# A change to a kernel

A Trainium2 kernel in Tile for eight cores. Each change is traced through the code before it is run; then its result is given, and at the end why.

## The inputs

From the reference program:

~~~python
D_MODEL = 2048
BATCH = 1
SEQ = 256
DEPTH = 1
HEAD_DIM = 128
MIX_WIDTH = D_MODEL
N_HEADS_TOTAL = MIX_WIDTH // HEAD_DIM
N_HEADS_SB = N_HEADS_TOTAL // 2
N_HEADS_DIL = N_HEADS_TOTAL - N_HEADS_SB
SB_WIDTH = N_HEADS_SB * HEAD_DIM
DIL_WIDTH = N_HEADS_DIL * HEAD_DIM
IN_WIDTH = 3 * (SB_WIDTH + DIL_WIDTH)
IN_SPLITS = (SB_WIDTH, 2 * SB_WIDTH, 3 * SB_WIDTH, 3 * SB_WIDTH + DIL_WIDTH, 3 * SB_WIDTH + 2 * DIL_WIDTH)
D_FF = -(-8 * D_MODEL // (3 * 256)) * 256
PLI_DIM = 256
BLOCK = 128
DIL_GROUPS = ((128, 1), (512, 4), (2048, 16))
NUM_BUCKETS = 32
MAX_DISTANCE = 2048
RMS_EPS = 1e-6
kernel_name = "hybrid_stickbreak_dilated_sandwich_trunk"
_first_inputs = setup_float32
_narrow_inputs = setup_float32
~~~

The reference program's inputs, by name, type and shape, before any split over the cores:

~~~text
x: bfloat16 [1, 256, 2048]
p: bfloat16 [1, 1, 256, 256]
ln_mix_pre: bfloat16 [1, 2048]
w_in: bfloat16 [1, 2048, 6144]
ln_head: bfloat16 [1, 2048]
w_out: bfloat16 [1, 2048, 2048]
ln_mix_post: bfloat16 [1, 2048]
rel_bias: bfloat16 [32, 8]
ln_ffn_pre: bfloat16 [1, 2048]
w_gate_up: bfloat16 [1, 2048, 11264]
w_down: bfloat16 [1, 5632, 2048]
ln_ffn_post: bfloat16 [1, 2048]
ln_pli: bfloat16 [1, 2048]
w_pli_gate: bfloat16 [1, 2048, 2048]
w_pli_proj: bfloat16 [1, 256, 2048]
~~~

## The kernel

This version passes the check below.

~~~python
import math
import ml_dtypes
import numpy as np
import concourse.bass as bass
from concourse import mybir
BF = mybir.dt.bfloat16
F16 = mybir.dt.float16
F32 = mybir.dt.float32
ACT = mybir.ActivationFunctionType
ALU = mybir.AluOpType
AX = mybir.AxisListType
ENG = mybir.EngineType
CORES = ("core_a", "core_b", "hbm")
GROUPS = [list(range(8))]
P = 128
KT = 16
EPS = 1e-6
NEG = -1.0e30
HS = 2.0 ** -5
ZS = 1.0 / math.sqrt(128.0)
OUTSTANDING = 3
def input_shard_spec():
    return {
        "w_in": (None, None, "hbm"),
        "ln_head": (None, "hbm"),
        "w_out": (None, "hbm", None),
        "rel_bias": (None, ("core_a", "core_b")),
        "w_down": (None, CORES, None),
        "w_pli_gate": (None, None, CORES),
        "w_pli_proj": (None, None, CORES),
    }
def _bucket(d):
    if d < 16:
        return d
    v = 16 + int(np.float32(np.log(np.float32(d) / np.float32(16))) / np.float32(math.log(2048 / 16)) * np.float32(16))
    return min(v, 31)
def _tables():
    onehot = np.zeros((2, 34, 383), np.float32)
    lnc = np.full((2, 383), NEG, np.float32)
    for j in range(383):
        d = j - 127
        if d > 0:
            lnc[0, j] = 0.0
        if d < 0:
            continue
        c = int(d <= 128) + int(d % 4 == 0) + int(d % 16 == 0)
        onehot[1, _bucket(d), j] = 1.0
        if c:
            lnc[1, j] = math.log(c)
    hi = lnc.astype(ml_dtypes.bfloat16).astype(np.float32)
    onehot[:, 32] = hi
    onehot[:, 33] = lnc - hi
    i = np.arange(P)
    ident = np.eye(P, dtype=np.float32)
    tri = -(i[:, None] >= i[None, :]).astype(np.float32)
    f32 = np.zeros((2, P, 257), np.float32)
    f32[0, :, 0:P] = tri
    f32[0, :, P:2 * P] = -1.0
    f32[0, :, 256] = EPS
    bf = np.zeros((2, P, 2 * P), np.float32)
    bf[:, :, 0:P] = ident[::-1]
    bf[1, :, P:] = ident
    h16 = np.zeros((2, P, P), np.float32)
    h16[1] = math.sqrt(EPS)
    return (onehot.astype(ml_dtypes.bfloat16), f32, bf.astype(ml_dtypes.bfloat16), h16.astype(np.float16),
            ident.astype(ml_dtypes.bfloat16))
def kernel(tc, ins, outs):
    nc = tc.nc
    out = outs[0]
    onehot_np, f32_np, bf_np, h16_np, id_np = _tables()
    onehot_d = nc.inline_tensor(onehot_np, name="c_onehot")
    f32_d = nc.inline_tensor(f32_np, name="c_f32")
    bf_d = nc.inline_tensor(bf_np, name="c_bf")
    h16_d = nc.inline_tensor(h16_np, name="c_h16")
    id_d = nc.inline_tensor(id_np, name="c_id")
    order = tc.manual_schedule(engines={ENG.PE, ENG.Activation, ENG.DVE, ENG.Pool, ENG.SP})
    with (
        tc.sbuf_pool(name="w", bufs=1) as wp,
        tc.sbuf_pool(name="c", bufs=1) as cp,
        tc.sbuf_pool(name="a", bufs=1) as ap,
        tc.psum_pool(name="big", bufs=4) as pb,
        tc.psum_pool(name="sm", bufs=2) as psm,
        tc.psum_pool(name="pz", bufs=2) as pz,
        tc.tile_pool(name="dr", bufs=1, space=bass.MemoryType.DRAM) as dp,
    ):
        def pair(shape, dt, nm):
            return [ap.tile(shape, dt, name=f"{nm}{h}") for h in range(2)]
        ys = pair([P, 8, KT, 16], BF, "ys")
        yr = pair([P, 8, KT, 16], BF, "yr")
        hs = pair([P, KT, 16], BF, "hs")
        hr = pair([P, 8, KT, 16], BF, "hr")
        rs = pair([P, 16], F32, "rs")
        rr = pair([P, 8, 16], F32, "rr")
        zs = ys
        zr = pair([P, 8, KT, 16], BF, "zr")
        us = pair([P, KT, 16], BF, "us")
        ur = pair([P, 8, KT, 16], BF, "ur")
        qs = pair([P, 16], F32, "qs")
        qr = pair([P, 8, 16], F32, "qr")
        os_ = pair([P, 256], BF, "os")
        orr = pair([P, 8, 256], BF, "or")
        shared = [t[:] for t in (*yr, *hr, *rr, *zr, *ur, *qr, *orr)]
        with tc.collective(replica_groups=GROUPS, shared_outs=shared, sems=16) as cc, order:
            sems = iter(cc.sems)
            def allgather(dst, src, pat):
                s = next(sems)
                inc = cc.remote_dma_broadcast_einops(dst[:], src[:], remote_sem=s, repeat=pat)
                cc.wait_inc(s, inc, acquire=[dst[:]])
            def alltoall(dst, src):
                s = next(sems)
                inc = cc.remote_dma_broadcast_einops(
                    dst[:].rearrange("p r k t -> p r (k t)"), src[:].rearrange("p r k t -> p r (k t)"),
                    remote_sem=s, rearrange="R p S f -> S p R f")
                cc.wait_inc(s, inc, acquire=[dst[:]])
            pid = nc.sync.partition_id()
            pid_g = nc.gpsimd.partition_id()
            par = pid & 1
            in_range = "the core index is in range(8)"
            grp = nc.s_assert_within(pid >> 1, 0, 3, skip_runtime_bounds_check_because=in_range)
            par_g = pid_g & 1
            grp_g = nc.s_assert_within(pid_g >> 1, 0, 3, skip_runtime_bounds_check_because=in_range)
            epool = tc.sbuf_pool(name="e", bufs=1)
            ep = epool.__enter__()
            tpool = tc.sbuf_pool(name="te", bufs=2)
            tp = tpool.__enter__()
            bulk = []
            def after(d, e, why):
                tc.add_manual_dep(
                    d.ins, e.ins.name,
                    mybir.DependencyInfo(mybir.DependencyClass.Sync, mybir.DependencyReason.DATA), reason=why)
            def load(o, i, gate=None):
                d = nc.sync.dma_start(out=o, in_=i)
                if gate is not None:
                    after(d, gate, "bulk load behind a send")
                if len(bulk) >= OUTSTANDING:
                    after(d, bulk[-OUTSTANDING], "bulk loads leave room for exchanges")
                bulk.append(d)
            x = ins["x"]
            xt = [ep.tile([P, 2048], BF, name=f"xt{b}") for b in range(2)]
            cid = cp.tile([P, P], BF, name="cid")
            grow = cp.tile([P, P], BF, name="grow")
            nc.gpsimd.memset(grow[:], 0.0)
            relb = cp.tile([34, 2], BF, name="relb")
            nc.gpsimd.memset(relb[32:34, :], 1.0)
            onehot = cp.tile([34, 383], BF, name="onehot")
            nc.scalar.dma_start(out=cid[:], in_=id_d[:, :])
            load(xt[0][:], x[0, 0:P, :])
            identb = cid[:]
            gains = ["ln_mix_pre", "ln_mix_post", "ln_ffn_pre", "ln_ffn_post", "ln_pli"]
            nc.scalar.dma_start(out=relb[0:32, :], in_=ins["rel_bias"][:, :])
            nc.scalar.dma_start(out=grow[0:16, :], in_=ins[gains[0]][0].rearrange("(k p) -> k p", p=P))
            nc.sync.dma_start(out=onehot[:], in_=onehot_d[bass.ds(par, 1), :, :].rearrange("a p n -> (a p) n"))
            cbf = cp.tile([P, 2 * P], BF, name="cbf")
            flip = cbf[:, 0:P]
            identd = cbf[:, P:2 * P]
            nc.gpsimd.dma_start(out=cbf[:], in_=bf_d[bass.ds(par_g, 1), :, :].rearrange("a p n -> (a p) n"))
            ones_1 = cp.tile([P, P], BF, name="ones_1")
            nc.vector.memset(ones_1[:], 1.0)
            ones_h = cp.tile([P, P], BF, name="ones_h")
            nc.vector.memset(ones_h[:], 1.0 / 128)
            ones_d = cp.tile([P, P], BF, name="ones_d")
            nc.vector.memset(ones_d[:], 1.0 / 2048)
            epst = cp.tile([P, 1], F32, name="epst")
            nc.vector.memset(epst[:], EPS)
            lnhs = cp.tile([P, 1], F32, name="lnhs")
            nc.vector.memset(lnhs[:], math.log(HS))
            nc.scalar.preload_act_table_set("natural_log_exp_and_others")
            w_in = ins["w_in"][0].rearrange("(k p) n -> p k n", p=P)
            win = []
            for s in range(3):
                t = ep.tile([P, KT, 256], BF, name=f"win{s}")
                for k in range(2):
                    load(t[:, 8 * k:8 * k + 8, :], w_in[:, 8 * k:8 * k + 8, bass.ds(grp * 256 + s * 1024, 256)])
                win.append(t)
                if s == 0:
                    load(xt[1][:], x[0, P:2 * P, :])
            wout = []
            for s in range(2):
                t = wp.tile([P, 2048], BF, name=f"wout{s}")
                load(t[:], ins["w_out"][0, bass.ds(grp * 256 + s * P, P), :])
                wout.append(t)
            wgu = ins["w_gate_up"][0].rearrange("(k p) n -> p k n", p=P)
            gu_w = []
            for j, n in enumerate((256, 448)):
                gu_w.append((wp.tile([P, KT, n], BF, name=f"wg{j}"), wp.tile([P, KT, n], BF, name=f"wu{j}")))
            def load_gu(j, i, ks=range(4), gate=None):
                c0, n, nch = ((0, 256, 2), (256, 448, 4))[j]
                t = gu_w[j][i]
                st = KT // nch
                for k in ks:
                    if k < nch:
                        load(t[:, st * k:st * k + st, :],
                             wgu[:, st * k:st * k + st, bass.ds(pid * 704 + 5632 * i + c0, n)], gate=gate)
                        gate = None
            load_gu(0, 0)
            load_gu(0, 1)
            def small(shape, dt=F32):
                return psm.tile(shape, dt, name="sm")
            def big(shape, dt=F32):
                return pb.tile(shape, dt, name="big")
            def rsqrt(dst, src, scale=1.0, bias=0.0, eps=None):
                nc.scalar.activation(out=dst, in_=src, func=ACT.Ln, scale=scale, bias=epst[:] if eps is None else eps)
                nc.scalar.activation(out=dst, in_=dst, func=ACT.Exp, scale=-0.5, bias=bias)
            def bck(a, n):
                return a.unsqueeze(2).to_broadcast([P, a.shape[1], n])
            ssx = cp.tile([P, 2, 4], F32, name="ssx")
            rx = cp.tile([P, 2], F32, name="rx")
            dg = [cp.tile([P, 2, P], BF, name=f"dg{b}") for b in range(2)]
            hT = ep.tile([P, KT, 256], F16, name="hT")
            gT = cp.tile([P, P], F32, name="gT")
            gT0 = cp.tile([P, 16], F32, name="gT0")
            def gain(i):
                return gT[:, 16 * i:16 * i + 16]
            bvs = cp.tile([2, 2, 383], BF, name="bvs")
            bvd = dp.tile([2, 2, 512], BF, name="bvd")
            tT = cp.tile([P, 2, 2, 256], BF, name="tT")
            def keep_warm(n):
                ps = big([P, P])
                for i in range(n):
                    nc.tensor.matmul(ps[:], lhsT=ones_1[:], rhs=ones_1[:], start=True, stop=True)
            keep_warm(44)
            bv_ps = small([2, 383])
            nc.tensor.matmul(bv_ps[:], lhsT=relb[:], rhs=onehot[:], start=True, stop=True)
            keep_warm(14)
            junk = [ys[b][:].rearrange("p r k t -> p (r k t)") for b in range(2)]
            nc.scalar.activation(out=junk[0][:, 0:1024], in_=xt[0][:, 0:1024], func=ACT.Square, accum_out=ssx[:, 0, 0:1])
            nc.vector.scalar_tensor_tensor(out=junk[0][:, 1024:2048], in0=xt[0][:, 1024:2048], scalar=1.0,
                                           in1=xt[0][:, 1024:2048], op0=ALU.mult, op1=ALU.mult,
                                           accum_out=ssx[:, 0, 1:2])
            nc.vector.tensor_tensor(out=ssx[:, 0, 2:3], in0=ssx[:, 0, 0:1], in1=ssx[:, 0, 1:2], op=ALU.add)
            nc.scalar.copy(out=bvs[:, 0], in_=bv_ps[:])
            nc.vector.tensor_tensor(out=bvs[:, 1], in0=bv_ps[:], in1=bvs[:, 0], op=ALU.subtract)
            cf32 = cp.tile([P, 257], F32, name="cf32")
            nc.gpsimd.dma_start(out=cf32[:], in_=f32_d[bass.ds(par_g, 1), :, :].rearrange("a p n -> (a p) n"))
            for i, g in enumerate(gains):
                if i:
                    nc.gpsimd.dma_start(out=grow[16 * i:16 * i + 16, :], in_=ins[g][0].rearrange("(k p) -> k p", p=P))
            lnh = ins["ln_head"][0].rearrange("(c p) -> c p", p=P)
            nc.gpsimd.dma_start(out=grow[80:82, :], in_=lnh[bass.ds(grp_g * 2, 2), :])
            tri = cf32[:, 0:P]
            negones = cf32[:, P:2 * P]
            epsh = cf32[:, 256:257]
            ones_s = cp.tile([P, P], F16, name="ones_s")
            nc.gpsimd.dma_start(out=ones_s[:], in_=h16_d[bass.ds(par_g, 1), :, :].rearrange("a p n -> (a p) n"))
            rsqrt(rx[:, 0:1], ssx[:, 0, 2:3], scale=1.0 / 2048, bias=lnhs[:])
            nc.scalar.dma_start(out=bvd[:, :, 0:383], in_=bvs[:])
            gps = small([P, 16], BF)
            nc.tensor.transpose(gps[:], grow[0:16, :], cid[0:16, 0:16])
            nc.vector.tensor_copy(out=gT0[:], in_=gps[:])
            def diag(b):
                nc.vector.tensor_scalar(out=dg[b][:, 0], in0=identb, scalar1=rx[:, b:b + 1], scalar2=None, op0=ALU.mult)
                nc.vector.scalar_tensor_tensor(out=dg[b][:, 1], in0=identb, scalar=rx[:, b:b + 1], in1=dg[b][:, 0],
                                               op0=ALU.mult, op1=ALU.subtract)
            def transpose_x(b, j):
                ps = big([P, 4, P])
                for k in range(4):
                    kt = 4 * j + k
                    for i in range(2):
                        nc.tensor.matmul(ps[:, k, :], lhsT=xt[b][:, kt * P:(kt + 1) * P], rhs=dg[b][:, i],
                                         start=(i == 0), stop=(i == 1))
                if j != 1:
                    nc.vector.tensor_tensor(out=hT[:, 4 * j:4 * j + 4, b * P:(b + 1) * P], in0=ps[:],
                                            in1=bck(gT0[:, 4 * j:4 * j + 4], P), op=ALU.mult)
                else:
                    for k in range(4):
                        kt = 4 * j + k
                        nc.scalar.activation(out=hT[:, kt, b * P:(b + 1) * P], in_=ps[:, k, :], func=ACT.Copy,
                                             scale=gT0[:, kt:kt + 1])
            diag(0)
            for j in range(4):
                transpose_x(0, j)
            bsrc = bvd[0:2, 0:2, 0:256]
            for i in range(2):
                nc.scalar.dma_start(out=tT[:, :, i], in_=bass.AP(tensor=bsrc.tensor, offset=bsrc.offset + 1024 * i,
                                                                 ap=[[1, P], [512, 2], [1, 256]]))
            nc.scalar.activation(out=junk[1], in_=xt[1][:], func=ACT.Square, accum_out=ssx[:, 1, 2:3])
            rsqrt(rx[:, 1:2], ssx[:, 1, 2:3], scale=1.0 / 2048, bias=lnhs[:])
            diag(1)
            xo = ep.tile([32, 2048], BF, name="xo")
            for h in range(2):
                nc.gpsimd.dma_start(out=xo[16 * h:16 * h + 16, :], in_=x[0, bass.ds(pid_g * 16 + h * P, 16), :])
            pt = ep.tile([P, 2, 256], BF, name="pt")
            nc.gpsimd.dma_start(out=pt[:], in_=ins["p"][0, 0].rearrange("(b p) n -> p b n", p=P))
            wpp = wp.tile([P, 2, 256], BF, name="wpp")
            nc.gpsimd.dma_start(out=wpp[:], in_=ins["w_pli_proj"][0].rearrange("(k p) n -> p k n", p=P))
            qkT = [ap.tile([P, 2, 256], F16, name=f"qk{s}") for s in range(2)]
            vt = ap.tile([P, 2, 256], F16, name="vt")
            def proj_qk(s, h, c):
                ps = big([P, P])
                for kt in range(KT):
                    nc.tensor.matmul(ps[:], lhsT=win[s][:, kt, c * P:(c + 1) * P], rhs=hT[:, kt, h * P:(h + 1) * P],
                                     start=(kt == 0), stop=(kt == KT - 1))
                nc.scalar.activation(out=qkT[s][:, c, h * P:(h + 1) * P], in_=ps[:], func=ACT.Copy,
                                     scale=(ZS / HS if s == 0 else 1.0 / HS))
            def proj_v(h):
                ps = big([P, 256])
                for kt in range(KT):
                    nc.tensor.matmul(ps[:], lhsT=hT[:, kt, h * P:(h + 1) * P], rhs=win[2][:, kt, :],
                                     start=(kt == 0), stop=(kt == KT - 1))
                nc.vector.tensor_scalar(out=vt[:, h], in0=ps[:], scalar1=1.0 / HS, scalar2=None, op0=ALU.mult)
            st = {}
            def att_z(h):
                nb = h + 1
                z = pz.tile([P, 2, nb, P], F32, name="z")
                first = True
                for c in range(2):
                    q = qkT[0][:, c, h * P:(h + 1) * P]
                    for kb in range(nb):
                        off = (h - kb) * P
                        nc.tensor.matmul(z[:, c, kb], lhsT=qkT[1][:, c, kb * P:(kb + 1) * P], rhs=q, start=first,
                                         stop=False, skip_group_check=True)
                        first = False
                        for i in range(2):
                            nc.tensor.matmul(z[:, c, kb], lhsT=flip, rhs=tT[:, i, c, off:off + P], start=False,
                                             stop=(i == 1 and kb == nb - 1 and c == 1), skip_group_check=True)
                zq = pz.tile([P, 2, nb, P], F32, name="z")
                first = True
                for c in range(2):
                    nc.tensor.matmul(zq[:, c], lhsT=qkT[0][:, c, h * P:(h + 1) * P], rhs=qkT[1][:, c, 0:nb * P],
                                     start=first, stop=False, skip_group_check=True)
                    first = False
                    for kb in range(nb):
                        off = (h - kb) * P
                        for i in range(2):
                            nc.tensor.matmul(zq[:, c, kb], lhsT=tT[:, i, c, off:off + P], rhs=flip, start=False,
                                             stop=(i == 1 and kb == nb - 1 and c == 1), skip_group_check=True)
                az = tp.tile([P, 2, 2, P], F32, name="az")[:, :, 0:nb]
                nc.scalar.activation(out=az, in_=z[:], func=ACT.Abs)
                nc.scalar.activation(out=az, in_=az, func=ACT.Exp, scale=-1.0)
                nc.scalar.activation(out=az, in_=az, func=ACT.Ln, bias=1.0)
                mx = tp.tile([P, 2], F32, name="mx")
                nc.vector.tensor_reduce(out=mx[:], in_=zq[:].rearrange("p c k t -> p c (k t)"), axis=AX.X, op=ALU.max,
                                        negate=True)
                dm = tp.tile([P, 2, P], BF, name="dm")
                for c in range(2):
                    nc.vector.tensor_scalar(out=dm[:, c], in0=identd, scalar1=mx[:, c:c + 1], scalar2=None,
                                            op0=ALU.mult)
                sp = tp.tile([P, 2, 2, P], F32, name="sp")[:, :, 0:nb]
                nc.vector.scalar_tensor_tensor(out=sp, in0=z[:], scalar=0.0, in1=az, op0=ALU.max, op1=ALU.add)
                st[h] = z, sp, dm
            def att_tri(h, cs=(0, 1)):
                z, sp, dm = st[h]
                nb = h + 1
                for c in cs:
                    for kb in range(nb):
                        nc.tensor.matmul(z[:, c, kb], lhsT=ones_1[:], rhs=dm[:, c], start=False, stop=False,
                                         skip_group_check=True)
                for c in cs:
                    for kb in range(nb):
                        nc.tensor.matmul(z[:, c, kb], lhsT=tri, rhs=sp[:, c, kb], start=False,
                                         stop=(kb == nb - 1 and c == 1), skip_group_check=True)
                    if nb == 2:
                        nc.tensor.matmul(z[:, c, 0], lhsT=negones, rhs=sp[:, c, 1], start=False, stop=(c == 1),
                                         skip_group_check=True)
            def att_exp(h):
                z, sp, dm = st[h]
                nb = h + 1
                a = tp.tile([P, 2, 2, P], F16, name="asb")[:, :, 0:nb]
                nc.scalar.activation(out=a, in_=z[:], func=ACT.Exp)
                st[h] = a
            def att_pv(h):
                a = st[h]
                nb = h + 1
                o_ps = small([P, 2, 2, P])
                for c in range(2):
                    for kb in range(nb):
                        nc.tensor.matmul(o_ps[:, 0, c], lhsT=vt[:, kb, c * P:(c + 1) * P], rhs=a[:, c, kb],
                                         start=(kb == 0), stop=(kb == nb - 1))
                for kb in range(nb):
                    nc.tensor.matmul(o_ps[:, 1], lhsT=ones_s[:], rhs=a[:, :, kb], start=(kb == 0), stop=(kb == nb - 1))
                sq = tp.tile([P, 2, 2, P], BF, name="hsq")
                nc.scalar.activation(out=sq[:], in_=o_ps[:], func=ACT.Square)
                st[h] = o_ps, sq
            oT = [ap.tile([P, 2, P], BF, name=f"oT{h}") for h in range(2)]
            def att_norm(h):
                o_ps, sq = st[h]
                ms = small([P, 2, P])
                for i in range(2):
                    nc.tensor.matmul(ms[:], lhsT=ones_h[:], rhs=sq[:, i], start=(i == 0), stop=(i == 1))
                r = tp.tile([P, 2, P], F32, name="hr_")
                rsqrt(r[:], ms[:], eps=epsh)
                for c in range(2):
                    nc.vector.scalar_tensor_tensor(out=oT[h][:, c], in0=o_ps[:, 0, c], scalar=gT[:, 80 + c:81 + c],
                                                   in1=r[:, c], op0=ALU.mult, op1=ALU.mult)
            def out_proj(h):
                for j in range(4):
                    ps = big([P, 4, P])
                    for k in range(4):
                        kt = 4 * j + k
                        for s in range(2):
                            nc.tensor.matmul(ps[:, k, :], lhsT=wout[s][:, kt * P:(kt + 1) * P], rhs=oT[h][:, s],
                                             start=(s == 0), stop=(s == 1))
                    dst = ys[h][:, :, 4 * j:4 * j + 4, :].rearrange("p r k t -> p k r t")
                    src = ps[:].rearrange("p k (r t) -> p k r t", r=8)
                    if j % 2:
                        nc.scalar.copy(out=dst, in_=src)
                    else:
                        nc.vector.tensor_copy(out=dst, in_=src)
                alltoall(yr[h], ys[h])
                sent["y", h] = cc.last_trigger
            sent = {}
            x2 = [ap.tile([P, KT, 16], F32, name=f"x2_{h}") for h in range(2)]
            xoT = ap.tile([P, 2, KT, 16], F32, name="xoT")
            gg = cp.tile([P, KT], F32, name="gg")
            xg = ap.tile([P, 2, KT, 16], F32, name="xg")
            def gains_t():
                gps = small([P, P], BF)
                nc.tensor.transpose(gps[:], grow[:], identb)
                nc.vector.tensor_copy(out=gT[:], in_=gps[:])
            def residual():
                nc.vector.tensor_tensor(out=gg[:], in0=gain(1), in1=gain(2), op=ALU.mult)
                xo_ps = small([P, KT, 32], BF)
                for kt in range(KT):
                    nc.tensor.transpose(xo_ps[:, kt, :], xo[:, kt * P:(kt + 1) * P], cid[0:32, 0:32])
                nc.vector.tensor_copy(out=xoT[:].rearrange("p h k t -> p k h t"),
                                      in_=xo_ps[:].rearrange("p k (h t) -> p k h t", h=2))
                for h in range(2):
                    nc.gpsimd.tensor_tensor(out=xg[:, h], in0=xoT[:, h], in1=bck(gain(2), 16), op=ALU.mult)
            hp = ap.tile([P, 2, 256], F32, name="hp")
            def pli_proj():
                p_ps = small([P, 2, 2, P], BF)
                for b in range(2):
                    for k in range(2):
                        nc.tensor.transpose(p_ps[:, k, b, :], pt[:, b, k * P:(k + 1) * P], identb)
                pT_ = ap.tile([P, 2, 2, P], BF, name="pT")
                nc.vector.tensor_copy(out=pT_[:], in_=p_ps[:])
                for c in range(2):
                    ps = small([P, 256])
                    for k in range(2):
                        nc.tensor.matmul(ps[:], lhsT=wpp[:, k, c * P:(c + 1) * P],
                                         rhs=pT_[:, k].rearrange("p b t -> p (b t)"), start=(k == 0), stop=(k == 1))
                    nc.vector.tensor_copy(out=hp[:, c], in_=ps[:])
            def bcr(r):
                return r.unsqueeze(1).to_broadcast([P, KT, 16])
            def stat(src):
                sq = cpool_t([P, KT, 16], BF, "csq")
                nc.scalar.activation(out=sq[:], in_=src, func=ACT.Square)
                ms = small([P, 16])
                for kt in range(KT):
                    nc.tensor.matmul(ms[:], lhsT=ones_d[:], rhs=sq[:, kt, :], start=(kt == 0), stop=(kt == KT - 1))
                return ms
            ctp = tc.sbuf_pool(name="ct", bufs=2)
            ctp_ = ctp.__enter__()
            def cpool_t(shape, dt, nm):
                return ctp_.tile(shape, dt, name=nm)
            def fold(rv):
                ps = pz.tile([P, KT, 16], F32, name="z")
                for r_ in range(8):
                    nc.tensor.matmul(ps[:], lhsT=identb, rhs=rv[:, r_], start=(r_ == 0), stop=(r_ == 7))
                return ps
            ch = {}
            def chain1_fold(h):
                ps = fold(yr[h])
                sq = cpool_t([P, KT, 16], BF, "csq")
                nc.scalar.activation(out=sq[:], in_=ps[:], func=ACT.Square)
                yh = cpool_t([P, KT, 16], F32, "yh")
                nc.vector.tensor_tensor(out=yh[:], in0=ps[:], in1=bck(gg[:], 16), op=ALU.mult)
                yg = cpool_t([P, KT, 16], F32, "yg")
                nc.vector.tensor_tensor(out=yg[:], in0=ps[:], in1=bck(gain(1), 16), op=ALU.mult)
                ch[h] = sq, yh, yg
            def chain1_a(h):
                sq, yh, yg = ch[h]
                ms = small([P, 16])
                for kt in range(KT):
                    nc.tensor.matmul(ms[:], lhsT=ones_d[:], rhs=sq[:, kt, :], start=(kt == 0), stop=(kt == KT - 1))
                r = cpool_t([P, 16], F32, "cr")
                rsqrt(r[:], ms[:])
                nc.vector.tensor_tensor(out=yh[:], in0=yh[:], in1=bcr(r[:]), op=ALU.mult)
                nc.vector.tensor_tensor(out=hs[h][:], in0=yh[:], in1=xg[:, h], op=ALU.add)
                allgather(hr[h], hs[h], "R p k t -> S p R k t")
                sent["h", h] = cc.last_trigger
                nc.vector.tensor_tensor(out=yg[:], in0=yg[:], in1=bcr(r[:]), op=ALU.mult)
                nc.vector.tensor_tensor(out=x2[h][:], in0=yg[:], in1=xoT[:, h], op=ALU.add)
            def chain1_b(h):
                ms = stat(x2[h][:])
                rsqrt(rs[h][:], ms[:])
                allgather(rr[h], rs[h], "R p t -> S p R t")
            def chain2(h):
                ps, sq, yg = z_ps[h]
                ms = small([P, 16])
                for kt in range(KT):
                    nc.tensor.matmul(ms[:], lhsT=ones_d[:], rhs=sq[:, kt, :], start=(kt == 0), stop=(kt == KT - 1))
                r = cpool_t([P, 16], F32, "cr")
                rsqrt(r[:], ms[:])
                nc.vector.tensor_tensor(out=yg[:], in0=yg[:], in1=bcr(r[:]), op=ALU.mult)
                nc.vector.tensor_tensor(out=us[h][:], in0=yg[:], in1=x2[h][:], op=ALU.add)
                allgather(ur[h], us[h], "R p k t -> S p R k t")
            def chain2_b(h):
                ms = stat(us[h][:])
                rsqrt(qs[h][:], ms[:])
                allgather(qr[h], qs[h], "R p t -> S p R t")
            for c in range(2):
                proj_qk(0, 0, c)
            for c in range(2):
                proj_qk(1, 0, c)
            att_z(0)
            proj_v(0)
            att_tri(0)
            att_exp(0)
            gains_t()
            transpose_x(1, 0)
            transpose_x(1, 1)
            att_pv(0)
            transpose_x(1, 2)
            transpose_x(1, 3)
            att_norm(0)
            proj_qk(0, 1, 0)
            residual()
            out_proj(0)
            load_gu(1, 0, gate=sent["y", 0])
            proj_qk(0, 1, 1)
            proj_qk(1, 1, 0)
            pli_proj()
            proj_qk(1, 1, 1)
            chain1_fold(0)
            att_z(1)
            chain1_a(0)
            load_gu(1, 1, gate=sent["h", 0])
            proj_v(1)
            att_tri(1)
            att_exp(1)
            fT = [ap.tile([P, 6, P], BF, name=f"fT{h}") for h in range(2)]
            def ffn_mix():
                nc.scalar.copy(out=wmx[:, :, 0:64], in_=gu_w[1][0][:, :, 384:448])
                nc.vector.tensor_copy(out=wmx[:, :, 64:128], in_=gu_w[1][1][:, :, 384:448])
            def up_tiles(j):
                tg, tu = gu_w[min(j, 1)]
                if j < 2:
                    return [(tg, 0), (tg, P), (tu, 0), (tu, P)]
                return [(tg, 256), (tu, 256), (wmx, 0)]
            up_ps = {}
            def ffn_up(h, j, tiles=None):
                if (h, j) not in up_ps:
                    up_ps[h, j] = big([P, 4, P])
                ps = up_ps[h, j]
                for i, (t, c0) in enumerate(up_tiles(j)):
                    if tiles is not None and i not in tiles:
                        continue
                    for kt in range(KT):
                        nc.tensor.matmul(ps[:, i, :], lhsT=t[:, kt, c0:c0 + P], rhs=hr[h][:, :, kt, :],
                                         start=(kt == 0), stop=(kt == KT - 1))
                return ps
            def ffn_act(h, j, ps):
                r2 = rr[h][:].rearrange("p r t -> p (r t)")
                def act(gv, uv, dst, n, np_, up0):
                    def r2b(p0):
                        return r2[p0:p0 + np_].unsqueeze(1).to_broadcast([np_, n, P])
                    g1 = tp.tile([P, 2, P], F32, name="g1")[0:np_, 0:n]
                    nc.vector.tensor_tensor(out=g1, in0=gv, in1=r2b(0), op=ALU.mult)
                    s1 = tp.tile([P, 2, P], F32, name="s1")[0:np_, 0:n]
                    nc.scalar.activation(out=s1, in_=g1, func=ACT.Exp, scale=-1.0)
                    u1 = tp.tile([P, 2, P], F32, name="u1")[0:np_, 0:n]
                    nc.vector.tensor_tensor(out=u1, in0=uv, in1=r2b(up0), op=ALU.mult)
                    nc.vector.tensor_tensor(out=u1, in0=u1, in1=g1, op=ALU.mult)
                    nc.scalar.activation(out=s1, in_=s1, func=ACT.Ln, bias=1.0)
                    nc.scalar.activation(out=s1, in_=s1, func=ACT.Exp, scale=-1.0)
                    nc.vector.tensor_tensor(out=dst, in0=s1, in1=u1, op=ALU.mult)
                if j < 2:
                    act(ps[:, 0:2], ps[:, 2:4], fT[h][:, 2 * j:2 * j + 2, :], 2, P, 0)
                else:
                    act(ps[:, 0:1], ps[:, 1:2], fT[h][:, 4:5, :], 1, P, 0)
                    act(ps[0:64, 2:3], ps[64:128, 2:3], fT[h][0:64, 5:6, :], 1, 64, 64)
            def ffn_down(h, j):
                ps = big([P, 4, P])
                for k in range(4):
                    kt = 4 * j + k
                    for c in range(6):
                        nc.tensor.matmul(ps[:, k, :], lhsT=wd[:, c, kt * P:(kt + 1) * P], rhs=fT[h][:, c, :],
                                         start=(c == 0), stop=(c == 5))
                for i in range(2):
                    dst = zs[h][:, :, 4 * j + 2 * i:4 * j + 2 * i + 2, :].rearrange("p r k t -> p k r t")
                    src = ps[:, 2 * i:2 * i + 2].rearrange("p k (r t) -> p k r t", r=8)
                    if i:
                        nc.scalar.copy(out=dst, in_=src)
                    else:
                        nc.vector.tensor_copy(out=dst, in_=src)
            def swap_z(h, k0, k1):
                s_ = next(sems)
                dst = zr[h][:, :, k0:k1, :]
                inc = cc.remote_dma_broadcast_einops(
                    dst.rearrange("p r k t -> p r (k t)"), zs[h][:, :, k0:k1, :].rearrange("p r k t -> p r (k t)"),
                    remote_sem=s_, rearrange="R p S f -> S p R f")
                cc.wait_inc(s_, inc, acquire=[dst])
            z_ps = {}
            def z_fold(h, k0, k1):
                if h not in z_ps:
                    z_ps[h] = pz.tile([P, KT, 16], F32, name="z"), tp.tile([P, KT, 16], BF, name="csq"), \
                        tp.tile([P, KT, 16], F32, name="yg")
                ps, sq, yg = z_ps[h]
                for r_ in range(8):
                    nc.tensor.matmul(ps[:, k0:k1], lhsT=identb, rhs=zr[h][:, r_, k0:k1], start=(r_ == 0), stop=(r_ == 7))
                nc.scalar.activation(out=sq[:, k0:k1], in_=ps[:, k0:k1], func=ACT.Square)
                nc.vector.tensor_tensor(out=yg[:, k0:k1], in0=ps[:, k0:k1], in1=bck(gT[:, 48 + k0:48 + k1], 16),
                                        op=ALU.mult)
            def pli_gain(q):
                nc.vector.tensor_tensor(out=wpg[:, 4 * q:4 * q + 4, :], in0=wpg[:, 4 * q:4 * q + 4, :],
                                        in1=bck(gT[:, 64 + 4 * q:68 + 4 * q], 256), op=ALU.mult)
            def pli_mm(h, cs, t=None):
                if t is None:
                    xs = tp.tile([P, 2, 8, 16], BF, name="xs")
                    nc.gpsimd.tensor_copy(out=xs[:].rearrange("p k r t -> p r k t"),
                                          in_=ur[h][:, :, bass.ds(pid_g * 2, 2), :])
                    th = tp.tile([P, 2, P], F32, name="th")
                    o1 = tp.tile([P, 2, P], BF, name="o1")
                    t = xs, th, o1, {}
                for c in cs:
                    g_ps = t[3][c] = big([P, P])
                    for kt in range(KT):
                        nc.tensor.matmul(g_ps[:], lhsT=wpg[:, kt, c * P:(c + 1) * P], rhs=ur[h][:, :, kt, :],
                                         start=(kt == 0), stop=(kt == KT - 1))
                return t
            def pli_sig(h, t, c):
                xs, th, o1, g_ps = t
                thc = th[:, c]
                nc.vector.tensor_tensor(out=thc, in0=g_ps[c][:], in1=qr[h][:].rearrange("p r t -> p (r t)"),
                                        op=ALU.mult)
                nc.scalar.activation(out=thc, in_=thc, func=ACT.Exp, scale=-1.0)
                nc.scalar.activation(out=thc, in_=thc, func=ACT.Ln, bias=1.0)
                nc.scalar.activation(out=thc, in_=thc, func=ACT.Exp, scale=-1.0)
                nc.vector.tensor_tensor(out=o1[:, c], in0=hp[:, c, h * P:(h + 1) * P], in1=thc, op=ALU.mult)
            def pli_fin(h, t, cs, dst):
                xs, th, o1, _ = t
                o_ps = small([P, len(cs), P])
                for i, c in enumerate(cs):
                    nc.tensor.matmul(o_ps[:, i, :], lhsT=xs[:, c].rearrange("p r t -> p (r t)"), rhs=identb,
                                     start=True, stop=False)
                    nc.tensor.matmul(o_ps[:, i, :], lhsT=o1[:, c, :], rhs=identb, start=False, stop=True)
                lo, hi = cs[0] * P, (cs[-1] + 1) * P
                nc.vector.tensor_copy(out=os_[h][:, lo:hi], in_=o_ps[:].rearrange("p c t -> p (c t)"))
                s_ = next(sems)
                inc = cc.remote_dma_broadcast_einops(dst, os_[h][:, lo:hi], remote_sem=s_, repeat="R p c -> S p R c")
                cc.wait_inc(s_, inc, acquire=[dst])
            att_pv(1)
            ffn_up(0, 0, [0])
            att_norm(1)
            ffn_up(0, 0, [1])
            out_proj(1)
            ffn_up(0, 0, [2])
            chain1_b(0)
            ctp.__exit__(None, None, None)
            tpool.__exit__(None, None, None)
            epool.__exit__(None, None, None)
            lpool = tc.sbuf_pool(name="l", bufs=1, reuse_waits="tile")
            lp = lpool.__enter__()
            tpool = tc.sbuf_pool(name="tl", bufs=2, reuse_waits="tile")
            tp = tpool.__enter__()
            ctp_ = tp
            wd = lp.tile([P, 6, 2048], BF, name="wd")
            for h in range(2):
                nc.vector.memset(fT[h][64:128, 5, :], 0.0)
            nc.vector.memset(wd[64:128, 5, :], 0.0)
            wdn = ins["w_down"][0]
            wpg = lp.tile([P, KT, 256], BF, name="wpg")
            wpgd = ins["w_pli_gate"][0].rearrange("(k p) n -> p k n", p=P)
            def load_late(gate):
                for k in range(5):
                    load(wd[:, k, :], wdn[k * P:(k + 1) * P, :], gate if k == 0 else None)
                load(wd[0:64, 5, :], wdn[640:704, :])
                for k in range(2):
                    load(wpg[:, 8 * k:8 * k + 8, :], wpgd[:, 8 * k:8 * k + 8, :])
            wmx = lp.tile([P, KT, P], BF, name="wmx")
            ffn_up(0, 0, [3])
            ffn_act(0, 0, up_ps[0, 0])
            ffn_up(0, 1, [0])
            chain1_fold(1)
            ffn_up(0, 1, [1])
            chain1_a(1)
            load_late(sent["h", 1])
            ffn_up(0, 1, [2, 3])
            ffn_mix()
            chain1_b(1)
            ffn_act(0, 1, up_ps[0, 1])
            g = ffn_up(0, 2)
            ffn_act(0, 2, g)
            for j in range(2):
                g = ffn_up(1, j)
                ffn_act(1, j, g)
            g = ffn_up(1, 2)
            ffn_act(1, 2, g)
            for q in range(4):
                pli_gain(q)
                ffn_down(0, q)
            swap_z(0, 0, 16)
            ffn_down(1, 0)
            ffn_down(1, 1)
            swap_z(1, 0, 8)
            z_fold(0, 0, 16)
            ffn_down(1, 2)
            chain2(0)
            ffn_down(1, 3)
            swap_z(1, 8, 16)
            z_fold(1, 0, 8)
            chain2_b(0)
            keep_warm(8)
            z_fold(1, 8, 16)
            keep_warm(5)
            chain2(1)
            g0 = pli_mm(0, [0, 1])
            chain2_b(1)
            pli_sig(0, g0, 0)
            pli_sig(0, g0, 1)
            pli_fin(0, g0, [0, 1], orr[0][:])
            g1 = pli_mm(1, [0])
            pli_mm(1, [1], g1)
            pli_sig(1, g1, 0)
            pli_sig(1, g1, 1)
            pli_fin(1, g1, [0], orr[1][:, :, 0:P])
            pli_fin(1, g1, [1], orr[1][:, :, P:256])
            for h in range(2):
                nc.sync.dma_start(out=out[0, h * P:(h + 1) * P, :], in_=orr[h][:].rearrange("p r c -> p (r c)"))
            tpool.__exit__(None, None, None)
            lpool.__exit__(None, None, None)
~~~

## The check

Each version is built for the chip and then run in the instruction-level simulator with its race detector on. The run must end, and the outputs must be finite and agree with the reference within bounds. A version can fail by a data race, a semaphore race, a deadlock, NaN or inf, wrong values, a read of memory that it has not written, or a refusal by the build. The simulator fills memory that was never written with NaN and refuses most reads of bytes that still belong to an earlier tile. Tile gives a tile its slot at its first write; tiles of one tag take their slots in the order in which the code first writes them, while other ready work may be reordered; a deadlock over slots is found when the kernel is built.

## Change 1, to the kernel above

~~~diff
--- before.py
+++ after.py
@@ -112,11 +112,8 @@
                     dst[:].rearrange("p r k t -> p r (k t)"), src[:].rearrange("p r k t -> p r (k t)"),
                     remote_sem=s, rearrange="R p S f -> S p R f")
                 cc.wait_inc(s, inc, acquire=[dst[:]])
-            pid = nc.sync.partition_id()
             pid_g = nc.gpsimd.partition_id()
-            par = pid & 1
             in_range = "the core index is in range(8)"
-            grp = nc.s_assert_within(pid >> 1, 0, 3, skip_runtime_bounds_check_because=in_range)
             par_g = pid_g & 1
             grp_g = nc.s_assert_within(pid_g >> 1, 0, 3, skip_runtime_bounds_check_because=in_range)
             epool = tc.sbuf_pool(name="e", bufs=1)
@@ -145,6 +142,9 @@
             onehot = cp.tile([34, 383], BF, name="onehot")
             nc.scalar.dma_start(out=cid[:], in_=id_d[:, :])
             load(xt[0][:], x[0, 0:P, :])
+            pid = nc.sync.partition_id()
+            par = pid & 1
+            grp = nc.s_assert_within(pid >> 1, 0, 3, skip_runtime_bounds_check_because=in_range)
             identb = cid[:]
             gains = ["ln_mix_pre", "ln_mix_post", "ln_ffn_pre", "ln_ffn_post", "ln_pli"]
             nc.scalar.dma_start(out=relb[0:32, :], in_=ins["rel_bias"][:, :])
@@ -166,19 +166,14 @@
             nc.vector.memset(lnhs[:], math.log(HS))
             nc.scalar.preload_act_table_set("natural_log_exp_and_others")
             w_in = ins["w_in"][0].rearrange("(k p) n -> p k n", p=P)
-            win = []
-            for s in range(3):
-                t = ep.tile([P, KT, 256], BF, name=f"win{s}")
+            win = [ep.tile([P, KT, 256], BF, name=f"win{i}") for i in range(3)]
+            wout = [wp.tile([P, 2048], BF, name=f"wout{i}") for i in range(2)]
+            def load_in(i):
                 for k in range(2):
-                    load(t[:, 8 * k:8 * k + 8, :], w_in[:, 8 * k:8 * k + 8, bass.ds(grp * 256 + s * 1024, 256)])
-                win.append(t)
-                if s == 0:
-                    load(xt[1][:], x[0, P:2 * P, :])
-            wout = []
-            for s in range(2):
-                t = wp.tile([P, 2048], BF, name=f"wout{s}")
-                load(t[:], ins["w_out"][0, bass.ds(grp * 256 + s * P, P), :])
-                wout.append(t)
+                    load(win[i][:, 8 * k:8 * k + 8, :],
+                         w_in[:, 8 * k:8 * k + 8, bass.ds(grp * 256 + i * 1024, 256)])
+            load_in(0)
+            load(xt[1][:], x[0, P:2 * P, :])
             wgu = ins["w_gate_up"][0].rearrange("(k p) n -> p k n", p=P)
             gu_w = []
             for j, n in enumerate((256, 448)):
@@ -192,8 +187,6 @@
                         load(t[:, st * k:st * k + st, :],
                              wgu[:, st * k:st * k + st, bass.ds(pid * 704 + 5632 * i + c0, n)], gate=gate)
                         gate = None
-            load_gu(0, 0)
-            load_gu(0, 1)
             def small(shape, dt=F32):
                 return psm.tile(shape, dt, name="sm")
             def big(shape, dt=F32):
@@ -218,10 +211,10 @@
                 ps = big([P, P])
                 for i in range(n):
                     nc.tensor.matmul(ps[:], lhsT=ones_1[:], rhs=ones_1[:], start=True, stop=True)
-            keep_warm(44)
+            keep_warm(30)
             bv_ps = small([2, 383])
             nc.tensor.matmul(bv_ps[:], lhsT=relb[:], rhs=onehot[:], start=True, stop=True)
-            keep_warm(14)
+            keep_warm(16)
             junk = [ys[b][:].rearrange("p r k t -> p (r k t)") for b in range(2)]
             nc.scalar.activation(out=junk[0][:, 0:1024], in_=xt[0][:, 0:1024], func=ACT.Square, accum_out=ssx[:, 0, 0:1])
             nc.vector.scalar_tensor_tensor(out=junk[0][:, 1024:2048], in0=xt[0][:, 1024:2048], scalar=1.0,
@@ -230,6 +223,17 @@
             nc.vector.tensor_tensor(out=ssx[:, 0, 2:3], in0=ssx[:, 0, 0:1], in1=ssx[:, 0, 1:2], op=ALU.add)
             nc.scalar.copy(out=bvs[:, 0], in_=bv_ps[:])
             nc.vector.tensor_tensor(out=bvs[:, 1], in0=bv_ps[:], in1=bvs[:, 0], op=ALU.subtract)
+            nc.sync.dma_start(out=bvd[:, :, 0:383], in_=bvs[:])
+            load_in(1)
+            bsrc = bvd[0:2, 0:2, 0:256]
+            for i in range(2):
+                nc.sync.dma_start(out=tT[:, :, i], in_=bass.AP(tensor=bsrc.tensor, offset=bsrc.offset + 1024 * i,
+                                                               ap=[[1, P], [512, 2], [1, 256]]))
+            load_in(2)
+            for i in range(2):
+                load(wout[i][:], ins["w_out"][0, bass.ds(grp * 256 + i * P, P), :])
+            load_gu(0, 0)
+            load_gu(0, 1)
             cf32 = cp.tile([P, 257], F32, name="cf32")
             nc.gpsimd.dma_start(out=cf32[:], in_=f32_d[bass.ds(par_g, 1), :, :].rearrange("a p n -> (a p) n"))
             for i, g in enumerate(gains):
@@ -243,7 +247,6 @@
             ones_s = cp.tile([P, P], F16, name="ones_s")
             nc.gpsimd.dma_start(out=ones_s[:], in_=h16_d[bass.ds(par_g, 1), :, :].rearrange("a p n -> (a p) n"))
             rsqrt(rx[:, 0:1], ssx[:, 0, 2:3], scale=1.0 / 2048, bias=lnhs[:])
-            nc.scalar.dma_start(out=bvd[:, :, 0:383], in_=bvs[:])
             gps = small([P, 16], BF)
             nc.tensor.transpose(gps[:], grow[0:16, :], cid[0:16, 0:16])
             nc.vector.tensor_copy(out=gT0[:], in_=gps[:])
@@ -269,10 +272,6 @@
             diag(0)
             for j in range(4):
                 transpose_x(0, j)
-            bsrc = bvd[0:2, 0:2, 0:256]
-            for i in range(2):
-                nc.scalar.dma_start(out=tT[:, :, i], in_=bass.AP(tensor=bsrc.tensor, offset=bsrc.offset + 1024 * i,
-                                                                 ap=[[1, P], [512, 2], [1, 256]]))
             nc.scalar.activation(out=junk[1], in_=xt[1][:], func=ACT.Square, accum_out=ssx[:, 1, 2:3])
             rsqrt(rx[:, 1:2], ssx[:, 1, 2:3], scale=1.0 / 2048, bias=lnhs[:])
             diag(1)
@@ -313,7 +312,7 @@
                         for i in range(2):
                             nc.tensor.matmul(z[:, c, kb], lhsT=flip, rhs=tT[:, i, c, off:off + P], start=False,
                                              stop=(i == 1 and kb == nb - 1 and c == 1), skip_group_check=True)
-                zq = pz.tile([P, 2, nb, P], F32, name="z")
+                zq = big([P, 2, nb, P])
                 first = True
                 for c in range(2):
                     nc.tensor.matmul(zq[:, c], lhsT=qkT[0][:, c, h * P:(h + 1) * P], rhs=qkT[1][:, c, 0:nb * P],
@@ -324,10 +323,15 @@
                         for i in range(2):
                             nc.tensor.matmul(zq[:, c, kb], lhsT=tT[:, i, c, off:off + P], rhs=flip, start=False,
                                              stop=(i == 1 and kb == nb - 1 and c == 1), skip_group_check=True)
+                st[h] = z, zq
+            def att_sp(h):
+                z, zq = st[h]
+                nb = h + 1
                 az = tp.tile([P, 2, 2, P], F32, name="az")[:, :, 0:nb]
                 nc.scalar.activation(out=az, in_=z[:], func=ACT.Abs)
                 nc.scalar.activation(out=az, in_=az, func=ACT.Exp, scale=-1.0)
                 nc.scalar.activation(out=az, in_=az, func=ACT.Ln, bias=1.0)
+                sp = tp.tile([P, 2, 2, P], F32, name="sp")[:, :, 0:nb]
                 mx = tp.tile([P, 2], F32, name="mx")
                 nc.vector.tensor_reduce(out=mx[:], in_=zq[:].rearrange("p c k t -> p c (k t)"), axis=AX.X, op=ALU.max,
                                         negate=True)
@@ -335,7 +339,6 @@
                 for c in range(2):
                     nc.vector.tensor_scalar(out=dm[:, c], in0=identd, scalar1=mx[:, c:c + 1], scalar2=None,
                                             op0=ALU.mult)
-                sp = tp.tile([P, 2, 2, P], F32, name="sp")[:, :, 0:nb]
                 nc.vector.scalar_tensor_tensor(out=sp, in0=z[:], scalar=0.0, in1=az, op0=ALU.max, op1=ALU.add)
                 st[h] = z, sp, dm
             def att_tri(h, cs=(0, 1)):
@@ -424,6 +427,9 @@
                         nc.tensor.transpose(p_ps[:, k, b, :], pt[:, b, k * P:(k + 1) * P], identb)
                 pT_ = ap.tile([P, 2, 2, P], BF, name="pT")
                 nc.vector.tensor_copy(out=pT_[:], in_=p_ps[:])
+                st["p"] = pT_
+            def pli_proj2():
+                pT_ = st["p"]
                 for c in range(2):
                     ps = small([P, 256])
                     for k in range(2):
@@ -456,10 +462,9 @@
                 yh = cpool_t([P, KT, 16], F32, "yh")
                 nc.vector.tensor_tensor(out=yh[:], in0=ps[:], in1=bck(gg[:], 16), op=ALU.mult)
                 yg = cpool_t([P, KT, 16], F32, "yg")
-                nc.vector.tensor_tensor(out=yg[:], in0=ps[:], in1=bck(gain(1), 16), op=ALU.mult)
-                ch[h] = sq, yh, yg
+                ch[h] = ps, sq, yh, yg
             def chain1_a(h):
-                sq, yh, yg = ch[h]
+                ps, sq, yh, yg = ch[h]
                 ms = small([P, 16])
                 for kt in range(KT):
                     nc.tensor.matmul(ms[:], lhsT=ones_d[:], rhs=sq[:, kt, :], start=(kt == 0), stop=(kt == KT - 1))
@@ -469,6 +474,7 @@
                 nc.vector.tensor_tensor(out=hs[h][:], in0=yh[:], in1=xg[:, h], op=ALU.add)
                 allgather(hr[h], hs[h], "R p k t -> S p R k t")
                 sent["h", h] = cc.last_trigger
+                nc.vector.tensor_tensor(out=yg[:], in0=ps[:], in1=bck(gain(1), 16), op=ALU.mult)
                 nc.vector.tensor_tensor(out=yg[:], in0=yg[:], in1=bcr(r[:]), op=ALU.mult)
                 nc.vector.tensor_tensor(out=x2[h][:], in0=yg[:], in1=xoT[:, h], op=ALU.add)
             def chain1_b(h):
@@ -494,6 +500,7 @@
             for c in range(2):
                 proj_qk(1, 0, c)
             att_z(0)
+            att_sp(0)
             proj_v(0)
             att_tri(0)
             att_exp(0)
@@ -509,16 +516,18 @@
             out_proj(0)
             load_gu(1, 0, gate=sent["y", 0])
             proj_qk(0, 1, 1)
+            pli_proj()
             proj_qk(1, 1, 0)
-            pli_proj()
             proj_qk(1, 1, 1)
             chain1_fold(0)
             att_z(1)
             chain1_a(0)
+            att_sp(1)
             load_gu(1, 1, gate=sent["h", 0])
             proj_v(1)
             att_tri(1)
             att_exp(1)
+            pli_proj2()
             fT = [ap.tile([P, 6, P], BF, name=f"fT{h}") for h in range(2)]
             def ffn_mix():
                 nc.scalar.copy(out=wmx[:, :, 0:64], in_=gu_w[1][0][:, :, 384:448])
@@ -661,24 +670,26 @@
             wmx = lp.tile([P, KT, P], BF, name="wmx")
             ffn_up(0, 0, [3])
             ffn_act(0, 0, up_ps[0, 0])
+            load_late(sent["y", 1])
             ffn_up(0, 1, [0])
             chain1_fold(1)
             ffn_up(0, 1, [1])
             chain1_a(1)
-            load_late(sent["h", 1])
             ffn_up(0, 1, [2, 3])
+            ffn_act(0, 1, up_ps[0, 1])
             ffn_mix()
+            g = ffn_up(0, 2, [0, 1])
             chain1_b(1)
-            ffn_act(0, 1, up_ps[0, 1])
-            g = ffn_up(0, 2)
+            g = ffn_up(0, 2, [2])
             ffn_act(0, 2, g)
             for j in range(2):
                 g = ffn_up(1, j)
                 ffn_act(1, j, g)
+                pli_gain(2 * j)
+                pli_gain(2 * j + 1)
             g = ffn_up(1, 2)
             ffn_act(1, 2, g)
             for q in range(4):
-                pli_gain(q)
                 ffn_down(0, q)
             swap_z(0, 0, 16)
             ffn_down(1, 0)
@@ -689,17 +700,18 @@
             chain2(0)
             ffn_down(1, 3)
             swap_z(1, 8, 16)
+            chain2_b(0)
             z_fold(1, 0, 8)
-            chain2_b(0)
-            keep_warm(8)
+            g0 = pli_mm(0, [0, 1])
+            pli_sig(0, g0, 0)
+            pli_sig(0, g0, 1)
             z_fold(1, 8, 16)
             keep_warm(5)
             chain2(1)
-            g0 = pli_mm(0, [0, 1])
+            pli_fin(0, g0, [0, 1], orr[0][:])
+            keep_warm(16)
             chain2_b(1)
-            pli_sig(0, g0, 0)
-            pli_sig(0, g0, 1)
-            pli_fin(0, g0, [0, 1], orr[0][:])
+            keep_warm(8)
             g1 = pli_mm(1, [0])
             pli_mm(1, [1], g1)
             pli_sig(1, g1, 0)
~~~

### Trace

1. Hunks in order.
   - `pid`, `par`, `grp` move below the first `load`.
   - `win`/`wout` are created in lists, and `load_in(i)` replaces the loop.
   - `load_gu(0, *)` moves down.
   - `keep_warm` counts change to 30 and 16.
   - The `bvd` write and `tT` reads go from the scalar queue to the sync queue, among the weight loads.
   - `zq` goes from `pz` tag "z" to tag "big".
   - `att_z` splits into `att_z` and `att_sp`, passing `st[h]`; the `sp` allocation moves.
   - `pli_proj` splits, passing `st["p"]`.
   - The first write of `yg` moves from `chain1_fold` to `chain1_a`, so the fold bank is held longer.
   - Calls are reordered: `load_late` gated on `sent["y", 1]`, `ffn_act(0, 1)` and `pli_gain` earlier, `ffn_up(0, 2)` split, and the tail rearranged.

2. Names and registers. The first user of `par` is the `onehot` DMA, after the new definition. `grp` is first used when `load_in(0)` is called, and `pid` when `load_gu(0, 0)` is called; both calls come later. `in_range` stays above. The first `load` of `xt[0]` uses `x[0, 0:P, :]`, with no register. The `st` inside `load_gu` is a local and does not meet the later dictionary. Closed.

3. Weight coverage. `load_in` with i=0,1,2 and k=0,1 writes `win[i][:, 0:8]` and `[:, 8:16]` from column `grp*256 + i*1024`, the old columns. Both `wout` halves and `xt[1]` are still loaded. All three `load_in` calls precede the first `proj_qk` in code, so each read has its writer. Tile sizes and names are unchanged, so space does not grow.

4. Can the sync queue block itself? Its order is xt0, onehot, win0 (two), xt1, `bvd` write, win1, two `tT` reads, win2, wout, gate/up.
   - The `bvd` write waits for `bvs`, which needs `bv_ps`, hence `relb` (scalar queue and Pool memset) and `onehot` (earlier on sync).
   - On ACT and DVE, the work before `bvs` includes the squares of `xt[0]`, also loaded earlier.
   - PE ahead of `bv_ps` has only `keep_warm(30)`. None of these needs win1 or anything behind it.
   - The `OUTSTANDING` dependencies point at earlier loads only. No cycle.

5. Is the DRAM round trip ordered? The Trainium skill's DMA page says two DMAs on one queue are not ordered, so a completion wait is needed. `bvd` is a tile from `dp`, and the read AP is built on `bsrc.tensor`, so the RAW dependency is tracked on that tile and gets its semaphore. Write and reads shared one queue before as well (scalar); the tracked tile, not the queue, carries the order. Offsets: `1024*i` selects the hi or residual row in [2,2,512], step 512 the head, and the farthest column is 127+255=382, inside the written 383. Closed.

6. PSUM space: big 4 + sm 2 + z 2 = 8 banks. `zq` at nb=2 is 2·2·128·4 = 2048 bytes, one bank. At nb=1 it is 1024 bytes. Its only `start` is the first matmul, clearing the bits of its own bank; later first touches of columns find clear bits and overwrite, then the `flip` terms accumulate. No other group shares the bank.

7. Slots of tag "z" in first-write order: z(0) slot 0, fold(0) slot 1, z(1) slot 0, fold(1) slot 1, z_ps[0] slot 0, z_ps[1] slot 1. z(1) needs z(0)'s last reader, `att_exp(0)`, long past. Fold(0) is now read last in `chain1_a(0)`, after `att_z(1)` on PE; does z(1) need that slot? No, it takes slot 0. Fold(1) needs slot 1, freed by `chain1_a(0)`, which precedes it. z_ps[0] needs z(1), freed by `att_exp(1)`, and z_ps[1] needs fold(1), freed by `chain1_a(1)`. No wait points forward.

8. Tag "big": zq(1) is read by `tensor_reduce` in `att_sp(1)`, after `chain1_a(0)` on DVE. `chain1_a` takes only an "sm" tile on PE, and its inputs are ready: fold(0), `rs` statistics, `xg`. PE then goes to `proj_v(1)` with three other slots available. `att_tri(1)` waits for `dm` and `sp`, both issued by then. No cycle.

9. `yg` operands: `in0=ps[:]` is PSUM and the gain is SBUF, so one PSUM input on DVE. `yg` is written whole before the in-place multiply and `x2`. In the late pool `yg` has two slots: yg(1), z_ps[0], z_ps[1]; the third needs yg(1), finished by `chain1_a(1)`.

10. "sm" order around the split: xo_ps, p_ps, chain1_a's `ms`, two `pli_proj2` tiles, then att_pv(1)'s o_ps. Each is read by DVE or ACT before the slot two further on is wanted. `pT_` is in `ap`, bufs=1, written once; `hp` is filled before `pli_sig`.

11. Is the earlier `load_late` unsafe? `wd` and `wpg` overlay the e pool. Its readers, such as `proj_v(1)` and `residual`, are all earlier in code, and `reuse_waits="tile"` orders each new write after those that use its own bytes. The gate `sent["y", 1]` was set in `out_proj(1)`. Sync's waits involve nothing from `chain1_a(1)`, and load_gu(1,*) is already ahead. The wd memset covers rows 64:128 and the load rows 0:64, disjoint. `pli_gain` 0..3 runs over j=0,1 once per quarter, after the loads and before `pli_mm`.

12. FFN split: `ffn_up(0, 2, [2])` reads `wmx`, written by `ffn_mix` before it. Tiles 0 and 1 use `tg`, `tu` at column 256. The later `start` in that bank clears bits, not finished data. `ffn_act(0, 1)` needs rr[0], sent in `chain1_b(0)`.

13. Tail: `csq` first writes are z0, stat(0), z1, stat(1); z1 reuses z0's slot, last read in `chain2(0)`, and stat(1) reuses stat(0)'s. PE reaches `pli_mm(0)` after every core has triggered ur[0], swap_z(1) and, in code order, qr[0]; so all arrive without later work. xs on Pool waits only on ur[0]. The collective count is 2+2+2+3+2+2+3 = 16, equal to `sems=16`, in the same order on every core.

14. The riskiest new access is the longer-held fold bank read in `chain1_a(0)` after `att_z(1)`. It closes because `zq = big([P, 2, nb, P])` leaves the "z" tag with only one claimant there. With the DRAM round trip and slot reuse ordered, no fault remains in the printed lines, and a pass is forecast.

Verdict before the run: it passes the check (chance of passing: 88 in 100).

### Result

The version passed the check.

## Why change 1 passed

A near version deadlocked:

~~~text
concourse.bass_interp.DeadlockException: Deadlock detected!
Tile z_710 (needed by I-711, InstMatmult from kernel.py::318) is waiting for a slot of tag 'z' (without tag= or offset=, a tile's tag is its name) of pool 'pz' (bufs=2); all of that tag's slots are held by z_683, z_697.
If the tiles on a line above must be live at the same time, raise bufs= for their tag or give some of them another tag.
Core 0, ins I-712, InstMatmult from kernel.py::324 deadlocked waiting for instruction I-711, InstMatmult from kernel.py::318 to start in instruction I-712
[cut]
~~~

From that version to this one:

~~~diff
--- before.py
+++ after.py
@@ -313,5 +313,5 @@
                             nc.tensor.matmul(z[:, c, kb], lhsT=flip, rhs=tT[:, i, c, off:off + P], start=False,
                                              stop=(i == 1 and kb == nb - 1 and c == 1), skip_group_check=True)
-                zq = pz.tile([P, 2, nb, P], F32, name="z")
+                zq = big([P, 2, nb, P])
                 first = True
                 for c in range(2):
~~~

The change moves the first write of `yg`, which reads `ps`, out of `chain1_fold` into `chain1_a`. The fold bank, a "z" tile, is now held until after `att_z(1)` has been issued. Tag "z" of `pz` has two slots. At `att_z(1)` one is held by fold(0) and the other by z(1), so a third "z" tile has nowhere to go. The line that keeps this right is `zq = big([P, 2, nb, P])`: `zq` takes a bank of tag "big" instead.

The near version differs only there: `zq = pz.tile([P, 2, nb, P], F32, name="z")`. Its message says z_710, needed by I-711, waits for a slot while z_683 and z_697 hold both. Likely these are zq(1), fold(0) and z(1); the message names no roles. Fold(0) is freed only by the `yg` operation in `chain1_a(0)`. That operation itself reads only `ps` and `gain(1)`, but DVE issues it behind the multiply of `yh` by `r`, and `r` needs the `ones_d` matmuls, which PE issues behind zq(1)'s matmuls. z(1) is freed only by `att_exp(1)`, also later. The rule, two slots per tag and a wait until one is released, comes from the message and the code.

The kernel before the change kept `zq` in "z" safely because `chain1_fold(0)` then did every read of `ps`, so nothing that frees fold(0) was queued behind zq(1).

On a chip. No chip run of this version is shown, and a pass in the simulator leaves that open.

The trace in hindsight. Step 7 decided it, with step 14: only z(1) asks for a "z" slot while fold(0) is held. Step 5 is false in "`1024*i` selects the hi or residual row in [2,2,512], step 512 the head": `bvs` has the head on its partitions and hi or residual in its second dimension, so in `bvd` the offset `1024*i` selects the head and the step 512 goes from hi to residual, which is how `tT[:, i, c, off:off + P]` is read; its farthest column, 382, holds. Step 8 is false in "its inputs are ready: fold(0), `rs` statistics, `xg`": `chain1_a` reads no `rs`; it makes `r` from `sq`, and `rs` is written later in `chain1_b`. Step 13 is false in "PE reaches `pli_mm(0)` after every core has triggered ur[0], swap_z(1)": the second swap, `swap_z(1, 8, 16)`, is first waited for by `z_fold(1, 8, 16)`, which is issued after `pli_mm(0)`. Its count 2+2+2+3+2+2+3 = 16 holds, as do 2·2·128·4 = 2048 bytes and 4+2+2 = 8 banks. The pass settles, for the simulator, the sync-queue order and the early `load_late`.

To carry over. When a change moves a PSUM tile's last read past a later allocation, count the live tiles of that tag at each first write against `bufs`, and check whether the read that frees a slot is queued behind the write that wants it.
